# A change to a kernel

A Trainium2 kernel in Tile. Each change is traced through the code before it is run; then its result is given, and at the end why.

## The inputs

From the reference program:

~~~python
D_MODEL = 1024
BATCH = 1
SEQ = 256
DEPTH = 1
HEAD_DIM = 64
GRID_W = 64
NA_HEADS = 8
NA_WIN_ROWS = 8
NA_WIN_COLS = 16
NA_QCOL_BLOCK = 16
NA_KCOL_BLOCK = NA_QCOL_BLOCK + NA_WIN_COLS
DIL_CONFIGS = ((128, 1), (512, 4), (2048, 16))
DIL_HEADS_PER_GROUP = 4
DIL_N_GROUPS = len(DIL_CONFIGS)
DIL_QBLOCK = 64
ROT_DIM = HEAD_DIM // 4
ROPE_THETA = 500000.0
NA_WIDTH = NA_HEADS * HEAD_DIM
DIL_WIDTH = DIL_N_GROUPS * DIL_HEADS_PER_GROUP * HEAD_DIM
DIL_OUT_WIDTH = DIL_HEADS_PER_GROUP * HEAD_DIM
IN_WIDTH = 3 * NA_WIDTH + 3 * DIL_WIDTH + 2 * D_MODEL
PEER_HEADS = 8
PEER_NKEYS = 128
PEER_NEXPERTS = PEER_NKEYS * PEER_NKEYS
PEER_QDIM = 256
PEER_TOPK = 16
PEER_CHUNK = 256
PLE_DIM = 256
RMS_EPS = 1e-6
N_META = 16
EPS = 1e-6
SB_HEADS = 8
SB_HEAD_DIM = D_MODEL // 16
SB_WIDTH = SB_HEADS * SB_HEAD_DIM
SB_BLOCK = 128
GLA_HEADS = 4
GLA_DV = D_MODEL // 8
GLA_DK = GLA_DV // 2
GLA_WIDTH = GLA_HEADS * GLA_DV
GLA_KW = GLA_HEADS * GLA_DK
GLA_GATE_RANK = 16
def setup_inputs(seed=0):
    out = dict(first_inputs(seed))
    for name, value in second_inputs(seed + 1).items():
        if name != "x":
            out[name + "_2"] = value
    return out
def setup_inputs(seed=0):
    import zlib
    import numpy as np
    out = dict(_drawn_inputs(seed))
    spreads = {}
    factors = {'qk_norm_dil': 2.736,
     'norm_ple': 3.172,
     'b_gate_up_2': 2.716,
     'sb_norm_g_2': 9.507,
     'gla_norm_g_2': 16.177,
     'norm2_g_2': 9.083,
     'norm_f_g_2': 8.279}
    for name, (base, spread) in spreads.items():
        noise = np.random.default_rng([zlib.crc32(name.encode()), seed]).standard_normal(out[name].shape)
        drawn = base * np.exp(spread * noise) if base else spread * noise
        out[name] = jnp.asarray(drawn.astype(out[name].dtype))
    for name, factor in factors.items():
        out[name] = (out[name] * factor).astype(out[name].dtype)
    return out
~~~

## The kernel

This version passes the check below. Parts that the changes do not touch are left out, as marked.

~~~python
from contextlib import ExitStack
import numpy as np
import concourse.bass as bass
import concourse.tile as tile
from concourse import mybir
F32 = mybir.dt.float32
F32R = mybir.dt.float32r
F16 = mybir.dt.float16
BF16 = mybir.dt.bfloat16
U32 = mybir.dt.uint32
AF = mybir.ActivationFunctionType
OP = mybir.AluOpType
AX = mybir.AxisListType
NEG = -1.0e30
EPS = 1e-6
TILES = 2
META = 16
LEVELS = 7
GSCALE = 2.0 ** 15
CST = {}
def _columns():
    off, table = 0, {}
    for name, n in (("ident", 128), ("norm_mix", 8), ("norm_ffn", 8), ("norm_ple", 8), ("norm1", 8),
                    ("norm2", 8), ("norm_o", 8), ("b_gate", 2), ("na_q", 1), ("na_k", 1), ("dil_q", 64),
                    ("dil_k", 64), ("cos", 16), ("sin", 16), ("vmask", 8), ("kmask", 32)):
# ... lines 26 to 35 left out
def mixed(lists):
    return [step for steps in zip(*lists) for step in steps]
def _arrays(a):
    f = np.float32
    def col(g):
        return np.ascontiguousarray(np.asarray(g, f).reshape(-1, 128).T)
    def bcast(g):
        return np.ascontiguousarray(np.broadcast_to(np.asarray(g, f).reshape(1, -1), (128, g.size)))
    def moving(w, nk=4, width=256):
        k, n = w.shape
        w = np.asarray(w, f).reshape(k // (128 * nk), nk, 128, n // width, width)
        return np.ascontiguousarray(w.transpose(3, 0, 2, 1, 4)).reshape(-1, 128, 1024)
# ... lines 48 to 94 left out
    def put(dst, name, v):
        s, e = COLS[name]
        dst[:, s:e] = np.asarray(v, f).reshape(128, e - s)
    put(cst, "ident", np.eye(128))
    for name, src in (("norm_mix", "norm_mix"), ("norm_ffn", "norm_ffn"), ("norm_ple", "norm_ple"),
                      ("norm1", "norm1_g_2"), ("norm2", "norm2_g_2")):
        put(cst, name, col(a[src]))
    put(cst, "norm_o", np.concatenate([col(a["sb_norm_g_2"]), col(a["gla_norm_g_2"])], axis=1))
# ... lines 103 to 116 left out
    after = p[:, None] >= p[None, :]
# ... lines 118 to 123 left out
    before = p[:, None] < p[None, :]
# ... lines 125 to 130 left out
        half = 1 << i
        same = p[:, None] // (2 * half) == p[None, :] // (2 * half)
        lev[:, i] = same & (p[:, None] % (2 * half) < half) & (p[None, :] % (2 * half) >= half)
    lev[:, LEVELS] = np.eye(128)
    put(cst2, "gla", lev)
    o["cst2"] = cst2
    return o
def both(parts, k, s=slice(None)):
    t = parts[k // 4]
    return t[:, 0, k % 4, s], t[:, 1, k % 4, s]
class Kernel:
    RAW, AHEAD = 4, 2
    def __init__(self, tc, d, out):
        self.tc, self.nc, self.d, self.out = tc, tc.nc, d, out
        self.tasks, self.done, self.late, self.unsquared = [], set(), False, []
        self.extra = lambda: None
        self.other_table = True
    def c(self, name):
        s, e = COLS[name]
        return self.cst[:, s:e]
    def bank(self):
        return self.ps.tile([128, 512], F32, tag="bank", name="bank")
    def start(self, gen):
        self.tasks.append(gen)
    def tick(self):
        for g in list(self.tasks):
            if next(g, self) is self:
                self.tasks.remove(g)
        self.extra()
        self.second_parts()
    def until(self, *names):
        while not all(n in self.done for n in names):
            self.tick()
    def drain(self):
        while self.tasks:
            self.tick()
    def launch(self, gens, every, *needs):
        while not all(n in self.done for n in needs):
            yield
        for g in gens:
            self.start(g)
            for _ in range(every):
                yield
    def log_exp(self):
        if self.other_table:
            self.nc.scalar.preload_act_table_set("natural_log_exp_and_others")
        self.other_table = False
    def curve(self, out, src, func, **kw):
        self.nc.scalar.activation(out, src, func, **kw)
        self.other_table = True
    def stream(self, units):
        self.units, self.raws, self.parts, self.pending = units, [], {}, []
        self.n_load = self.n_split = self.n_used = 0
    def load_ahead(self):
        while self.n_load < min(self.n_split - len(self.pending) + self.RAW, len(self.units)):
            t = self.stream_pool.tile([128, 1024], F32, tag="raw", name="raw", bufs=self.RAW)
            self.nc.sync.dma_start(t, self.units[self.n_load])
            self.raws.append(t)
            self.n_load += 1
    def split_ahead(self, upto):
        while self.n_split < min(upto, len(self.units)):
            self.second_parts()
            self.load_ahead()
            raw = self.raws[self.n_split]
            parts = [self.stream_pool.tile([128, 1024], F32R, tag=n, name=n, bufs=self.AHEAD + 1)
                     for n in ("hi", "lo")]
            self.nc.scalar.activation(parts[0], raw, AF.Copy)
            self.parts[self.n_split] = parts
            self.pending.append((raw, *parts))
            self.raws[self.n_split] = None
            self.n_split += 1
    def second_parts(self):
        while self.pending:
            raw, hi, lo = self.pending.pop()
            self.nc.vector.tensor_tensor(lo, raw, hi.bitcast(F32), op=OP.subtract)
            self.load_ahead()
    def unit(self, k, ahead=AHEAD):
        i = self.n_used
        self.second_parts()
        self.split_ahead(i + 1 + ahead)
        self.n_used += 1
        return tuple(t.rearrange("p (k n) -> p k n", k=k) for t in self.parts.pop(i))
    def split(self, hi, lo, src):
        self.nc.scalar.activation(hi, src, AF.Copy)
        self.nc.vector.tensor_tensor(lo, src, hi.bitcast(F32), op=OP.subtract)
    def mm3(self, out, l, r, start, stop):
        mm = self.nc.tensor.matmul
        mm(out, l[0], r[0], start=start, stop=False)
        mm(out, l[0], r[1], start=False, stop=False)
        mm(out, l[1], r[0], start=False, stop=stop)
    def refined(self, y, v):
        nc = self.nc
        t = self.small.tile(list(v.shape), F32, tag=f"newton{v.free_size()}", name="newton")
        nc.vector.tensor_tensor(t, y, y, op=OP.mult)
        nc.vector.tensor_tensor(t, t, v, op=OP.mult)
        nc.vector.tensor_scalar(t, t, -0.5, 1.5, op0=OP.mult, op1=OP.add)
        nc.vector.tensor_tensor(y, y, t, op=OP.mult)
    def rsqrt(self, v, y):
        self.nc.scalar.activation(y, v, AF.Ln)
        self.nc.scalar.activation(y, y, AF.Exp, scale=-0.5)
    def squares(self, tt, half):
        junk = self.work.tile([128, 512], BF16, tag="junk", name="junk", bufs=1)
        self.nc.scalar.activation(junk, self.x[:, tt, 512 * half:512 * (half + 1)], AF.Square,
                                  accum_out=self.ss[:, half, tt:tt + 1])
    def scales(self, tts=slice(0, TILES)):
        nc = self.nc
        self.all_squares()
        self.log_exp()
        yield
        v, y = self.v[:, tts], self.y[:, tts]
        nc.vector.tensor_tensor(v, self.ss[:, 0, tts], self.ss[:, 1, tts], op=OP.add)
        nc.vector.tensor_scalar(v, v, 1.0 / 1024, EPS, op0=OP.mult, op1=OP.add)
        self.rsqrt(v, y)
        yield
        self.refined(y, v)
        self.done.add("y")
    def all_squares(self):
        while self.unsquared:
            self.squares(*self.unsquared.pop(0))
    def start_scales(self):
        self.done -= {"y", "spread"}
        self.start(self.scales())
    def spread_scales(self, dst):
        nc = self.nc
        while "y" not in self.done:
            yield
        diag = self.work.tile([128, 4, 128], F32, tag="row4", name="diag", bufs=2)[:, :TILES]
        for tt in range(TILES):
            nc.vector.tensor_scalar(diag[:, tt], self.c("ident"), self.y[:, tt:tt + 1], None, op0=OP.mult)
        yield
        b = self.bank()[:, :256]
        nc.tensor.matmul(b, self.ones, diag.rearrange("p i t -> p (i t)"), start=True, stop=True)
        yield
        nc.scalar.activation(dst, b, AF.Copy)
        self.done.add("spread")
    def pool(self, name, side=None):
        return self.tc.alloc_tile_pool(name=name, bufs=1, side=side, reuse_waits="tile")
    def turn(self, jobs, gain, parts):
        nc = self.nc
        banks = [self.chunks_t(h, half) for h, half, _ in jobs]
        yield
        scaled = []
        for (h, half, cols), b in zip(jobs, banks):
            t = self.work.tile([128, 4, 128], F32, tag="row4", name="turned", bufs=2)[:, :, :b.shape[2]]
            self.gained(t, b, gain, half)
            scaled.append(t)
        for (h, half, cols), t in zip(jobs, scaled):
            nc.scalar.activation(parts[half][:, 0, :, cols], t, AF.Copy)
        yield
        for (h, half, cols), t in zip(jobs, scaled):
            self.second(parts, half, cols, t)
    def chunks_t(self, h, half):
        rows = h.shape[0]
        b = self.bank().rearrange("p (c t) -> p c t", c=4)[:, :, :rows]
        for k in range(4):
            c = 128 * (4 * half + k)
            self.nc.tensor.transpose(b[:, k], h[:, c:c + 128], self.c("ident")[:rows, :rows])
        return b
    def gained(self, dst, b, gain, half):
        self.nc.vector.tensor_tensor(dst, b, gain[:, 4 * half:4 * half + 4, None].to_broadcast(list(b.shape)),
                                     op=OP.mult)
    def second(self, parts, half, cols, src):
        self.nc.vector.tensor_tensor(parts[half][:, 1, :, cols], src, parts[half][:, 0, :, cols].bitcast(F32),
                                     op=OP.subtract)
    def aim(self, gain, parts, off=0):
        self.target = (gain, parts, off)
    def turn_x(self, half):
        gain, parts, off = self.target
        return self.turn([(self.x[:, tt], half, slice(off + 128 * tt, off + 128 * (tt + 1)))
                          for tt in range(TILES)], gain, parts)
    def turn_last(self):
        for _ in self.turn_x(1):
            pass
    def project_n(self, ht, off, banks, extra=None):
        for u in range(2):
            w = self.unit(4)
            for i in range(len(banks)):
                for k in range(4):
                    kk = 4 * u + k
                    if i < TILES:
                        s = slice(off + 128 * i, off + 128 * (i + 1))
                        l = both(ht, kk, s)
                    else:
                        l = both(extra, kk)
                    self.mm3(banks[i], l, (w[0][:, k], w[1][:, k]), kk == 0, kk == 7)
            self.tick()
    def project_t(self, ht, out):
        w = self.unit(8)
        for k in range(8):
            self.mm3(out, (w[0][:, k], w[1][:, k]), both(ht, k), k == 0, k == 7)
        self.tick()
    def begin_t(self, ht, outs):
        w = [self.unit(8, self.AHEAD - 1 - i) for i in range(2)]
        for ks in (range(4), range(4, 8)):
            for (hi, lo), out in zip(w, outs):
                for k in ks:
                    self.mm3(out, (hi[:, k], lo[:, k]), both(ht, k), k == 0, k == 7)
                if self.late:
                    self.turn_last()
                    self.late = False
            self.tick()
        self.split_ahead(self.n_used + self.AHEAD)
    def evacuated(self, dst, src, func=AF.Copy, scale=1.0, name=None):
        self.nc.scalar.activation(dst, src, func, scale=scale)
        self.done.add(name)
        return
        yield
    def add_to_x(self, tt, half, src):
        xs = self.x[:, tt, 512 * half:512 * (half + 1)]
        self.nc.vector.tensor_tensor(xs, xs, src, op=OP.add)
        self.unsquared.append((tt, half))
    def turned(self, half):
        yield
        yield from self.turn_x(half)
        yield
        self.all_squares()
    def out_project(self, m):
        for half in range(2):
            banks = [self.bank() for _ in range(TILES)]
            for j in range(2):
                self.project_n(m, 0, [b[:, 256 * j:256 * (j + 1)] for b in banks])
            for tt in range(TILES):
                self.add_to_x(tt, half, banks[tt])
            if half == 0:
                self.start(self.turned(half))
        self.drain()
        self.late = True
    def first_mixer(self):
        nc, small = self.nc, self.small
        ident = self.c("ident")
        pool = self.pool("mix1")
        gate = pool.tile([128, 16, 256], F32, name="gate")
        oh = pool.tile([128, 6, 256], F32R, name="oh")
        ol = pool.tile([128, 6, 256], F32R, name="ol")
        spread = pool.tile([128, 256], F32, name="spread")
        lasting, pool = pool, self.pool("attend")
        work = pool
        bias = pool.tile([128, 8, 2, 256], F32, name="bias")
        dmask = pool.tile([128, 2, 768], F32, name="dmask")
        na = [pool.tile([128, 4, 256], F32, name=f"na{i}") for i in range(2)]
        dil = [pool.tile([128, 6, 256], F32, name=f"dil{i}") for i in range(2)]
        vna = pool.tile([128, 2, 8, 128], F32, name="vna")
        vdil = pool.tile([128, 2, 12, 128], F32, name="vdil")
        gqk = pool.tile([128, 1], F32, name="gqk")
        nc.gpsimd.memset(vna, 0.0)
        nc.gpsimd.memset(vdil, 0.0)
        ht = self.ht
        self.start_scales()
        self.start(self.spread_scales(spread))
        def load_masks():
            for h in range(8):
                nc.scalar.dma_start(bias[:, h].rearrange("p q k -> p (q k)"), self.d["na_bias"][:, 512 * h:512 * (h + 1)])
                yield
            nc.scalar.dma_start(dmask.rearrange("p q k -> p (q k)"), self.d["dil_mask"])
        self.start(load_masks())
        nc.vector.scalar_tensor_tensor(gqk, self.c("na_q"), 0.125, self.c("na_k"), op0=OP.mult, op1=OP.mult)
        def heads(banks, kind, parts, name):
            xn = work.tile([128, 2, 8, 64], F32, tag="xn", name="xn", bufs=2)
            sq = work.tile([128, 2, 8, 64], F32, tag="sq", name="sq", bufs=1)
            v = small.tile([128, 2, 8], F32, tag="hv", name="hv")
            y = small.tile([128, 2, 8], F32, tag="hy", name="hy")
            while "y" not in self.done:
                yield
            for tt in range(TILES):
                b8 = banks[tt].rearrange("p (h d) -> p h d", d=64)
                y1 = self.y[:, tt:tt + 1]
                nc.scalar.activation(sq[:, tt], b8, AF.Square, scale=y1)
                nc.vector.tensor_scalar(xn[:, tt], b8, y1, None, op0=OP.mult)
            yield
            nc.vector.tensor_reduce(v, sq, AX.X, OP.add)
            nc.vector.tensor_scalar(v, v, 1.0 / 64, EPS, op0=OP.mult, op1=OP.add)
            yield
            self.rsqrt(v, y)
            yield
            self.refined(y, v)
            for tt in range(TILES):
                nc.vector.tensor_tensor(xn[:, tt], xn[:, tt], y[:, tt, :, None].to_broadcast([128, 8, 64]),
                                        op=OP.mult)
            if kind == "dil":
                yield
                for tt in range(TILES):
                    ab = work.tile([128, 2, 8, 16], F32, tag="rot", name="rot", bufs=2)
# ... lines 413 to 440 left out
        def values(banks, dst, n, name):
            for tt in range(TILES):
                v = banks[tt][:, :64 * n].rearrange("p (h d) -> p h d", d=64)
                for r in range(2):
                    nc.scalar.activation(dst[:, tt, r:n:2, 64 * r:64 * (r + 1)], v[:, r:n:2], AF.Copy,
                                         scale=self.y[:, tt:tt + 1])
            self.done.add(name)
            return
            yield
        def scaled(s, den):
            for qt in range(2):
                nc.vector.tensor_scalar(s[:, qt], s[:, qt], den[:, qt:qt + 1], None, op0=OP.mult)
        outs = {}
        def na_head(h):
# ... lines 455 to 461 left out
            s = work.tile([128, 2, 256], F32, tag="s", name="s", bufs=2)
            m = small.tile([128, 2], F32, tag="m", name="m")
            den = small.tile([128, 2], F32, tag="den", name="den")
# ... lines 465 to 481 left out
            pt = work.tile([128, 2, 256], F32, tag="pt", name="pt", bufs=3)
# ... lines 483 to 493 left out
        def dil_head(hh):
# ... lines 495 to 503 left out
            s = work.tile([128, 2, 768], F32, tag="sd", name="sd", bufs=2)
            m = small.tile([128, 2, 2], F32, tag="md", name="md")
            den = small.tile([128, 2], F32, tag="den", name="den")
# ... lines 507 to 520 left out
            for step in range(5):
                yield
                if 1 <= step < 4:
                    pts[step - 1] = work.tile([128, 2, 256], F32, tag="pt", name="pt", bufs=3)
# ... lines 525 to 548 left out
        def gated(nb, b):
            nc.vector.tensor_tensor(gate[:, nb], b, spread, op=OP.mult)
            self.done.add(f"gate{nb}")
            return
            yield
        def attention():
            yield from self.launch([na_head(h) for h in range(8)], 2, "qa", "ka", "va")
            yield from self.launch([dil_head(h) for h in range(4)], 3, "qd", "kd", "qkd", "vd", "vd2")
        self.start(attention())
        for item in plan:
# ... lines 559 to 574 left out
        def weighed_na(u, b):
            g = gate[:, 2 * u:2 * u + 2]
            nc.vector.tensor_tensor(g, g, b, op=OP.mult)
            return
            yield
        def weighed_dil(n0, b):
            gd = gate[:, 8 + n0:10 + n0]
            nc.vector.tensor_tensor(gd, gd, b, op=OP.mult)
            nc.vector.tensor_tensor(gd, gd, gate[:, n0:n0 + 2], op=OP.add)
            half, at = divmod(n0, 4)
            self.split(merged[half][:, 0, at:at + 2], merged[half][:, 1, at:at + 2], gd)
            return
            yield
# ... lines 588 to 599 left out
        merged = [pool.tile([128, 2, 4, 256], F32R, name=f"m{i}") for i in range(2)]
# ... lines 601 to 616 left out
    BY_SCALAR = 2
    FILL_Q, FILL_U, QUIET = 1.4, 1.2, 2
    GROUPS_BY = 122
    def peer(self, gain, keys, sides_apart, aim, prefetch):
        nc, work = self.nc, self.work
        ident = self.c("ident")
        pool = self.pool("peer")
        ga = pool.tile([128, 128, 256], F32, name="ga")
        flat = ga.rearrange("p b t -> p (b t)")
        side = self.pool("picked", "right")
        i1t, i2t = [side.tile([128, 256], F32, name=f"i{i}t") for i in (1, 2)]
        pack = side.tile([128, 256, 2], F16, name="pack")
        top = [flat.shape[1]]
        def scratch(n):
            top[0] -= n
            return flat[:, top[0]:top[0] + n]
        self.log_exp()
        kt = scratch(keys.shape[1])
        nc.scalar.dma_start(kt, keys)
        ht = self.ht
        rows = flat[:, 2048:4096].rearrange("p (i d) -> p i d", i=2)
        turned = flat[:, 4096:6144].rearrange("p (g c t) -> p g c t", g=4, c=4)
        def rescaled():
            while "y" not in self.done:
# ... lines 641 to 646 left out
            for half in range(2):
                banks = [self.chunks_t(rows[:, tt], half) for tt in range(TILES)]
                yield
                for tt in range(TILES):
                    self.gained(turned[:, 2 * half + tt], banks[tt], gain, half)
            self.done.add("rows")
        def replaced():
            jobs = [(half, slice(128 * tt, 128 * (tt + 1)), turned[:, 2 * half + tt])
                    for half in range(2) for tt in range(TILES)]
            for half, cols, t in jobs:
                nc.scalar.activation(ht[half][:, 0, :, cols], t, AF.Copy)
                self.second(ht, half, cols, t)
# ... lines 659 to 663 left out
        def run(budget):
            while fill and budget > 0:
                cost, fn = fill.pop(0)
                fn()
                budget -= cost
# ... lines 669 to 715 left out
        def group(g):
            o2 = side.tile([128, 4, 128], F16, tag="o2", name="o2", bufs=2)
            o1 = work.tile([128, 4, 128], F32, tag="row4", name="o1", bufs=2)
            n = self.BY_SCALAR
            if n:
                away = side.tile([128, n, 128], F16, tag="away", name="away", bufs=1)
# ... lines 722 to 746 left out
        def activated(pair, b):
            s = slice(2 * pair, 2 * pair + 2)
            t0 = 4 * state["groups"]
            if t0 < 256:
                self.curve(ga[:, s, t0:], b[:, :, t0:], AF.Gelu)
            if t0:
                self.curve(b[:, :, :t0], b[:, :, :t0], AF.Gelu)
                nc.vector.tensor_tensor(ga[:, s, :t0], ga[:, s, :t0], b[:, :, :t0], op=OP.mult)
            state["blocks"] = 2 * pair + 2
            return
            yield
# ... lines 758 to 784 left out
        def weigh(i, at=0, n=4):
            a = weights[i] = self.ht[i % 2]
            self.split(a[:, 0, at:at + n], a[:, 1, at:at + n], ga[:, 4 * i + at:4 * i + at + n])
        def add_rows(blk, v, tt, halves):
            i, j = divmod(blk, 4)
            s = slice(128 * tt, 128 * (tt + 1))
            for ai, vi in ((0, 0), (0, 1), (1, 0)):
                for n in halves:
                    nc.tensor.matmul(acc[tt][n], weights[i][:, ai, j, s], v[vi][:, n],
                                     start=blk == 0 and ai == 0 and vi == 0, stop=blk == 127 and ai == 1)
        for at in range(4):
# ... lines 796 to 815 left out
        for at, (tt, n) in enumerate(order):
# ... lines 817 to 829 left out
    def top_k(self, score, scratch, i1t, i2t, pack):
# ... lines 831 to 844 left out
        def best(dst, idx, src):
            return [
                (0.2, lambda: nc.vector.max(dst[:, 0:8], src)),
                (0.2, lambda: nc.vector.max_index(idx[:, 0:8], dst[:, 0:8], src)),
                (0.2, lambda: nc.vector.match_replace(src, dst[:, 0:8], src, low)),
                (0.2, lambda: nc.vector.max(dst[:, 8:16], src)),
                (0.2, lambda: nc.vector.max_index(idx[:, 8:16], dst[:, 8:16], src)),
            ]
        def listed(tt, j):
            return best(v[:, tt, j], ix[:, tt, j], score[:, tt, j])
        def sums(tt, part):
            v2 = v[:, tt].rearrange("p (h s) k -> p h s k", s=2)
            a, nb, c = ((slice(0, 3), 16, slice(0, 48)), (slice(3, 16), 4, slice(48, 100)))[part]
            na = a.stop - a.start
            nc.vector.tensor_tensor(cand[:, tt, :, c].rearrange("p h (a b) -> p h a b", a=na),
                                    v2[:, :, 0, a, None].to_broadcast([128, 8, na, nb]),
                                    v2[:, :, 1, None, 0:nb].to_broadcast([128, 8, na, nb]), op=OP.add)
        def places(tt, side):
            src = ix[:, tt].rearrange("p (h s) k -> p h s k", s=2)[:, :, side, :, None]
            nc.scalar.activation(spread[:, tt, side], src.to_broadcast([128, 8, 16, 16]), AF.Copy)
        def unpacked():
            nc.vector.tensor_copy(t, pos)
            nc.vector.tensor_scalar(flag, t, 47.5, None, op0=OP.is_gt)
            for i, (op, n) in enumerate(((OP.logical_shift_right, 4), (OP.bitwise_and, 15),
                                         (OP.logical_shift_right, 2), (OP.bitwise_and, 3))):
                nc.vector.tensor_scalar(ints[i], pos, n, None, op0=op)
        def places_of(side):
            less = (9.0, 0.0)[side]
            nc.vector.scalar_tensor_tensor(t, ints[2 + side], less, ints[side], op0=OP.subtract, op1=OP.subtract)
            nc.vector.tensor_tensor(t, t, flag, op=OP.mult)
            nc.vector.tensor_tensor(ab[side], t, ints[side], op=OP.add)
        def found(tt, side):
            w = ab[side].rearrange("p (t h k) -> p t h k", t=2, h=8)[:, tt, :, None, :].to_broadcast([128, 8, 16, 16])
            io = self.iota16[:, None].to_broadcast([128, 8, 16, 16])
            nc.vector.tensor_tensor(eq[side], w, io, op=OP.is_equal)
        def taken(tt, side):
            nc.vector.tensor_tensor(eq[side], eq[side], spread[:, tt, side], op=OP.mult)
        def added(tt, side):
            e = eq[side]
            for n in (8, 4, 2):
                nc.vector.tensor_tensor(e[:, :, 0:n], e[:, :, 0:n], e[:, :, n:2 * n], op=OP.add)
            nc.vector.tensor_tensor(chosen[side].rearrange("p (t h k) -> p t h k", t=2, h=8)[:, tt],
                                    e[:, :, 0], e[:, :, 1], op=OP.add)
        def exps():
            g = chosen[2].rearrange("p (t h k) -> p t h k", t=2, h=8)
            nc.vector.tensor_tensor(g, sc, sc[:, :, :, 0:1].to_broadcast([128, 2, 8, 16]), op=OP.subtract)
            self.log_exp()
            for tt in range(TILES):
                nc.scalar.activation(g[:, tt], g[:, tt], AF.Exp, scale=self.y[:, tt:tt + 1])
        def gates():
            g = chosen[2].rearrange("p (j k) -> p j k", k=16)
            den = self.small.tile([128, 16], F32, tag="gden", name="gden")
            nc.vector.tensor_reduce(den, g, AX.X, OP.add)
            nc.vector.reciprocal(den, den)
            nc.vector.tensor_tensor(g, g, den[:, :, None].to_broadcast([128, 16, 16]), op=OP.mult)
        def turning():
            yield
            banks = []
            for tt in range(TILES):
                b = self.bank().rearrange("p (j t) -> p j t", j=4)
                for j in range(3):
                    nc.tensor.transpose(b[:, j], chosen[j][:, 128 * tt:128 * (tt + 1)], self.c("ident"))
                banks.append(b)
            yield
            for tt, b in enumerate(banks):
                ts = slice(128 * tt, 128 * (tt + 1))
                nc.scalar.activation(i1t[:, ts], b[:, 0], AF.Copy)
                nc.scalar.activation(i2t[:, ts], b[:, 1], AF.Copy)
                nc.scalar.activation(pack[:, ts, 1], b[:, 2], AF.Copy, scale=GSCALE)
                nc.vector.scalar_tensor_tensor(pack[:, ts, 0], b[:, 2], GSCALE, pack[:, ts, 1],
                                               op0=OP.mult, op1=OP.subtract)
            self.done.add("chosen")
        def selected():
            every = [(tt, side) for side in range(2) for tt in range(TILES)]
            ops = [(0.6, lambda tt=tt, part=part: sums(tt, part)) for part, tt in every]
            for h in range(0, 8, 2):
                ops.extend(mixed([best(sc[:, tt, h + k], pos.rearrange("p (t h k) -> p t h k", t=2, h=8)[:, tt, h + k],
                                       cand[:, tt, h + k]) for tt in range(TILES) for k in range(2)]))
                ops.append((0.0, lambda i=h // 2: places(*every[i])))
            ops += [(0.3, exps), (1.4, unpacked), (0.8, lambda: places_of(0)), (0.8, lambda: places_of(1)), (0.8, gates)]
            for tt, side in every:
                ops += [(1.2, lambda tt=tt, side=side, step=step: step(tt, side)) for step in (found, taken, added)]
            ops.append((0.1, lambda: self.start(turning())))
            return ops
        return listed, selected
    def ready_side(self):
        self.side = self.pool("side", "right")
        self.p_parts = [self.side.tile([128, 2, 256], F32R, name=n) for n in ("ph", "pl")]
        pt = self.work.tile([128, 4, 128], F32, tag="row4", name="ptr", bufs=2)
        self.nc.scalar.dma_start(pt.rearrange("p k t -> p (k t)"), self.d["pT"])
        yield
        pt = pt.rearrange("p (k a) t -> p k (a t)", k=2)
        self.split(*self.p_parts, pt)
    def side_input(self):
        nc = self.nc
        ht = self.ht
        self.lasting = self.pool("mixer")
        pool = self.pool("gated")
        ph, pl = self.p_parts
        pw = pool.tile([128, 2, 1024], F32, name="pw")
        self.start_scales()
        self.start(self.ready_mixer(pool))
        for u in range(2):
            w = self.unit(2)
            for tt in range(TILES):
                b = self.bank()
                s = slice(128 * tt, 128 * (tt + 1))
                for k in range(2):
                    self.mm3(b, (ph[:, k, s], pl[:, k, s]), (w[0][:, k], w[1][:, k]), k == 0, k == 1)
                if u == 0 and tt == 1 and self.late:
                    self.start(self.turn_x(1))
                    self.late = False
                self.tick()
                self.start(self.evacuated(pw[:, tt, 512 * u:512 * (u + 1)], b))
        self.until("y")
        self.aim(self.c("norm1"), self.mixer_x, META)
        def gated(half, banks):
            s = slice(512 * half, 512 * (half + 1))
            for tt in range(TILES):
                g = pool.tile([128, 512], F32, tag="sg", name="sg", bufs=2)
                self.curve(g, banks[tt], AF.Sigmoid, scale=self.y[:, tt:tt + 1])
                nc.vector.tensor_tensor(banks[tt], g, pw[:, tt, s], op=OP.mult)
                self.add_to_x(tt, half, banks[tt])
        for half in range(2):
            banks = [self.bank() for _ in range(TILES)]
            for j in range(2):
                self.project_n(ht, 0, [b[:, 256 * j:256 * (j + 1)] for b in banks])
            gated(half, banks)
            if half == 0:
                self.start(self.turned(half))
        self.drain()
        self.late = True
        pool.release()
        self.side.release()
    def ready_mixer(self, passing):
        nc, pool = self.nc, self.lasting
        self.mixer_x = [pool.tile([128, 2, 4, 272], F32R, name=f"mx{i}") for i in range(2)]
        c2 = pool.tile([128, N_CST2], F32, name="c2")
        rc = {}
        for name in ("tri", "metatri", "sel", "ones", "neg"):
            s, e = COLS[name]
            rc[name] = pool.tile([128, e - s], F32R, name="r_" + name)
        rc["ident"] = pool.tile([128, 128], F32R, name="rident")
        w_up = pool.tile([META, 256], F32, name="w_up")
        mss = pool.tile([META, 2], F32, name="mss")
        meta = passing.tile([META, 1024], F32, name="meta")
        mrow = passing.tile([META, 1024], F32, name="mrow")
        nc.scalar.dma_start(meta, self.d["meta"])
        nc.scalar.dma_start(c2, self.d["cst2"])
        nc.scalar.dma_start(w_up, self.d["w_up"])
        def k2(name):
            s, e = COLS[name]
            return c2[:, s:e]
        self.mixer = (rc, k2, w_up)
        yield
        yield
        nc.scalar.activation(mrow, meta, AF.Square, accum_out=mss[:, 0:1])
        nc.vector.tensor_scalar(mss[:, 0:1], mss[:, 0:1], 1.0 / 1024, EPS, op0=OP.mult, op1=OP.add)
        self.rsqrt(mss[:, 0:1], mss[:, 1:2])
        yield
        self.refined(mss[:, 1:2], mss[:, 0:1])
        nc.vector.tensor_scalar(mrow, meta, mss[:, 1:2], None, op0=OP.mult)
        yield
        for half in range(2):
            yield from self.turn([(mrow, half, slice(0, META))], self.c("norm1"), self.mixer_x)
            yield
        for name in ("tri", "metatri", "sel", "ones", "neg"):
            nc.vector.tensor_copy(rc[name], k2(name))
        nc.vector.tensor_copy(rc["ident"], self.c("ident"))
    def second_mixer(self):
        nc = self.nc
        pool = work = self.main = self.pool("mix2")
        rc, k2, w_up = self.mixer
        ht = self.mixer_x
        repeated = [t[:, :, :, 0:128] for t in self.ht]
        glr = pool.tile([META, 272], F32, name="glr")
        gq = pool.tile([128, 2, 272], F32, name="gq")
        gk = pool.tile([128, 2, 272], F32, name="gk")
        sq = pool.tile([128, 4, 256], F32, name="sq_t")
        sk = pool.tile([128, 4, 272], F32, name="sk_t")
        cum = pool.tile([128, 2, 272], F32, name="cum")
        sv = pool.tile([128, 2, 512], F32, name="sv")
        gv = pool.tile([128, 2, 512], F32, name="gv")
        gr = pool.tile([128, 2, 512], F32, name="gr")
        svm = pool.tile([128, 8, 64], F32, name="svm")
        gvm = pool.tile([META, 512], F32, name="gvm")
        cat = pool.tile([128, 2, 1024], F32, name="cat")
        spread = pool.tile([128, 272], F32, name="spread")
        nc.gpsimd.memset(spread[:, :META], 1.0)
        self.start_scales()
        self.start(self.spread_scales(spread[:, META:]))
        def repeat_meta():
            for half in range(2):
                for part in range(2):
                    src = ht[half][:, part, :, None, 0:META].bitcast(F32)
                    nc.vector.tensor_copy(repeated[half][:, part].rearrange("p k (h j) -> p k h j", h=8),
                                          src.to_broadcast([128, 4, 8, META]))
                yield
        self.start(repeat_meta())
        def decay():
            while "glr" not in self.done:
                yield
            y = pool.tile([128, 2, 272], F32, name="decay_y", tag="sq", bufs=2)
            e = pool.tile([128, 2, 272], F32, name="decay_e", tag="sq", bufs=2)
            bs = [self.bank()[:, :272] for _ in range(2)]
            for j in range(2):
                nc.tensor.matmul(bs[j], w_up[:, 128 * j:128 * (j + 1)], glr, start=True, stop=True)
            yield
            for j in range(2):
                nc.vector.tensor_scalar(y[:, j], bs[j], self.c("b_gate")[:, j:j + 1], None, op0=OP.add)
            nc.vector.scalar_tensor_tensor(e, y, -1.0, y, op0=OP.mult, op1=OP.max)
            yield
            nc.scalar.activation(e, e, AF.Exp, scale=-1.0)
            nc.scalar.activation(e, e, AF.Ln, bias=1.0)
            yield
            nc.vector.scalar_tensor_tensor(y, y, 0.0, e, op0=OP.min, op1=OP.subtract)
            for j in range(2):
                for s, n in ((0, META), (META, 128), (META + 128, 128)):
                    nc.vector.tensor_tensor_scan(cum[:, j, s:s + n], self.ones[:, :n], y[:, j, s:s + n], 0.0,
                                                 op0=OP.mult, op1=OP.add)
            self.done.add("cum")
        def scaled(dst, name, b, scale=1.0, off=0, rows=128):
            while "spread" not in self.done:
                yield
            nc.vector.scalar_tensor_tensor(dst, b[:rows, off:], scale, spread[:rows, off:], op0=OP.mult, op1=OP.mult)
            self.done.add(name)
        def features(*args):
            b = self.bank()[:, :272]
            self.project_t(ht, b)
            self.start(scaled(*args[:2], b, *args[2:]))
        self.start(decay())
        first = [self.bank()[:, :272] for _ in range(2)]
        self.begin_t(ht, first)
        self.start(scaled(glr, "glr", first[0], rows=META))
        self.start(scaled(gq[:, 0], "gq0", first[1], 0.125))
        features(gq[:, 1], "gq1", 0.125)
        for j in range(2):
            features(gk[:, j], f"gk{j}")
        self.start(self.linear(pool, k2, gq, gk, gv, gvm, gr, cum, cat))
        self.start(self.stick(pool, k2, rc, rc["ident"], sq, sk, sv, svm, cat))
        for j in range(4):
            features(sq[:, j], f"sq{j}", 0.125, META)
            features(sk[:, j], f"sk{j}")
        def rows(what, dst, banks):
            for tt in range(TILES):
                act = self.curve if what == "gr" else nc.scalar.activation
                act(dst[:, tt], banks[tt], AF.Silu if what == "gr" else AF.Copy, scale=self.y[:, tt:tt + 1])
            if what == "sv":
                nc.vector.tensor_tensor(svm, banks[2].rearrange("p (h d) -> p h d", h=8),
                                        self.c("vmask")[:, :, None].to_broadcast([128, 8, 64]), op=OP.mult)
            elif what == "gv":
                nc.scalar.activation(gvm, banks[2][:META], AF.Copy)
            else:
                self.log_exp()
            self.done.add(what)
            return
            yield
        for what, dst in (("sv", sv), ("gv", gv), ("gr", gr)):
            banks = [self.bank() for _ in range(2 if what == "gr" else 3)]
            for j in range(2):
                self.project_n(ht, META, [b[:, 256 * j:256 * (j + 1)] for b in banks], repeated)
            self.start(rows(what, dst, banks))
        self.drain()
        parts = [t[:, :, :, 0:256] for t in ht]
        for half in range(2):
            for _ in self.turn([(cat[:, tt], half, slice(128 * tt, 128 * (tt + 1))) for tt in range(TILES)],
                               self.c("norm_o"), parts):
                pass
        self.aim(self.c("norm2"), self.ht)
        self.out_project(parts)
        pool.release()
        self.lasting.release()
    def head_norm(self, src, dst, heads):
        nc = self.nc
        n = 512 // heads
        sq = self.main.tile([128, heads, n], F32, tag="sq", name="sq", bufs=2)
        v = self.small.tile([128, heads], F32, tag=f"nv{heads}", name="nv")
        y = self.small.tile([128, heads], F32, tag=f"ny{heads}", name="ny")
        s = src.rearrange("p (h d) -> p h d", h=heads)
        nc.scalar.activation(sq, s, AF.Square)
        yield
        nc.vector.tensor_reduce(v, sq, AX.X, OP.add)
        nc.vector.tensor_scalar(v, v, 1.0 / n, EPS, op0=OP.mult, op1=OP.add)
        yield
        self.rsqrt(v, y)
        yield
        self.refined(y, v)
        nc.vector.tensor_tensor(dst.rearrange("p (h d) -> p h d", h=heads), s,
                                y[:, :, None].to_broadcast([128, heads, n]), op=OP.mult)
    def stick(self, pool, k2, rc, rident, sq, sk, sv, svm, cat):
        nc, work = self.nc, pool
        mm = nc.tensor.matmul
        sv4 = sv.rearrange("p t (h d) -> p t h d", h=8)
        ats = [pool.tile([128, 3, 128], F32, name=f"at{h}") for h in range(8)]
        am = pool.tile([128, 256], F32, name="am")
        kbd = pool.tile([128, 4, 8, META], F32, name="kbd")
        def softplus(z, n, mask, out):
            e = work.tile([128, n], F32, tag=f"e{n}", name="e3", bufs=2 if mask is not None else 1)
            sp = work.tile([128, n], F32, tag=f"sp{n}", name="sp", bufs=2 if mask is not None else 1)
            hi = work.tile([128, n], F32R, tag=f"sph{n}", name="sph", bufs=2 if mask is not None else 1)
            lo = work.tile([128, n], F32R, tag=f"spl{n}", name="spl", bufs=2 if mask is not None else 1)
# ... lines 1146 to 1155 left out
        def meta_keys():
# ... lines 1157 to 1162 left out
            def products(dst, start, stop):
                for a in range(4):
                    mm(dst, kbd[:, a].rearrange("p h j -> p (h j)"), sq[:, a], start=start and a == 0,
                       stop=stop and a == 3, skip_group_check=True)
            products(z, True, True)
            yield
            parts = []
            yield from softplus(z, 256, None, parts)
            yield
            while state["heads"] < 8:
# ... lines 1173 to 1179 left out
        def head(h):
# ... lines 1181 to 1188 left out
            parts = []
            yield from softplus(z, 384, k2("below"), parts)
            yield
            for part in parts:
# ... lines 1193 to 1237 left out
    def linear(self, pool, k2, gq, gk, gv, gvm, gr, cum, cat):
        nc, work = self.nc, pool
        mm = nc.tensor.matmul
        s16 = 1.0 / 16.0
# ... lines 1242 to 1246 left out
        attn = [pool.tile([128, 4, 128], F32, name=f"attn{i}") for i in range(2)]
        for t in attn:
            nc.gpsimd.memset(t, 0.0)
        last = pool.tile([128, 2, 1], F32, name="last")
        qb = pool.tile([128, 2, 256], F32, name="qb")
        qm = pool.tile([128, 2, 256], F32, name="qm")
        k7 = pool.tile([128, 2, 128], F32, name="k7")
        km = pool.tile([128, 2, META], F32, name="km")
        s01 = pool.tile([128, 4, 128], F32, name="s01")
        sm = pool.tile([META, 4, 256], F32, name="sm")
        state = {"levels": 0}
        def level(i):
            if i < LEVELS:
                half = 1 << i
                x = work.tile([128, 2, 256], F32, tag="x", name="x", bufs=3)
                e = work.tile([128, 2, 256], F32, tag="xe", name="xe", bufs=2)
                def cut(t):
                    return t.rearrange("p a (n w) -> p a n w", w=2 * half)
# ... lines 1265 to 1288 left out
        while not all(n in self.done for n in ("cum", "gq0", "gq1", "gk0", "gk1")):
# ... lines 1290 to 1343 left out
    def ready_finish(self):
        self.side = self.pool("side", "right")
        self.norm_f = self.side.tile([128, 1024], F32, name="norm_f")
        self.nc.scalar.dma_start(self.norm_f, self.d["normf"].to_broadcast([128, 1024]))
        return
        yield
    def finish_tile(self, tt):
        nc = self.nc
        ends = [self.work.tile([128, 512], F32, tag="row4", name="end", bufs=2) for _ in range(2)]
        steps = self.scales(slice(tt, tt + 1))
        next(steps)
        for half in range(2):
# ... lines 1356 to 1362 left out
        for half in range(2):
            s = slice(512 * half, 512 * (half + 1))
            nc.sync.dma_start(self.out[128 * tt:128 * (tt + 1), s], ends[half])
    STAGES = ("mix1", "peer1", "ple", "mix2", "peer2")
    def stage_units(self, name):
        d = self.d
        names = {"mix1": ("w_qkv", "w_gates", "w_bna", "w_bdil", "w_out"), "peer1": ("w_q1", "u1", "v1"),
                 "ple": ("w_ple", "w_pg"), "mix2": ("w2_t", "w2_n", "w_out2"), "peer2": ("w_q2", "u2", "v2")}[name]
        return [d[n][i] for n in names for i in range(d[n].shape[0])]
    def build(self, stages=STAGES):
        nc, tc, d = self.nc, self.tc, self.d
        with ExitStack() as ctx:
            ctx.enter_context(tc.manual_schedule())
            const = ctx.enter_context(tc.tile_pool(name="const", bufs=1))
            self.stream_pool = ctx.enter_context(tc.tile_pool(name="stream", bufs=2))
            self.small = ctx.enter_context(tc.tile_pool(name="small", bufs=2))
            self.work = ctx.enter_context(tc.tile_pool(name="work", bufs=1))
            self.ps = ctx.enter_context(tc.tile_pool(name="ps", bufs=8, space=bass.MemoryType.PSUM))
            self.x = const.tile([128, TILES, 1024], F32, name="x")
# ... lines 1382 to 1385 left out
            self.cst = const.tile([128, N_CST], F32, name="cst")
            nc.scalar.dma_start(self.cst, d["cst"])
            self.ht = [const.tile([128, 2, 4, 256], F32R, name=f"ht{i}") for i in range(2)]
            self.ones = const.tile([128, 128], F32, name="all_ones")
            self.iota = const.tile([128, 128], F16, name="iota")
            self.ss = const.tile([128, 2, TILES], F32, name="ss")
            self.v = const.tile([128, TILES], F32, name="ms")
            self.y = const.tile([128, TILES], F32, name="y")
            self.iota16 = const.tile([128, 16, 16], F16, name="iota16")
# ... lines 1395 to 1405 left out
            if stages[0] == "mix2":
                self.lasting = self.pool("mixer")
                passing = self.pool("passing")
                self.start(self.ready_mixer(passing))
                self.drain()
                passing.release()
                self.aim(self.c("norm1"), self.mixer_x, META)
            else:
                self.aim(self.c(gains[stages[0]]), self.ht)
# ... lines 1415 to 1437 left out
def kernel(**inputs):
    import concourse.bacc as bacc
    from concourse.bass_utils import run_bass_kernel_spmd
    arrays = _arrays({k: np.asarray(v) for k, v in inputs.items()})
    nc = bacc.Bacc("TRN2", target_bir_lowering=False, num_devices=1)
    feed, d = {}, {}
    for name, a in arrays.items():
        feed[f"in_{name}_dram"] = a
        d[name] = nc.dram_tensor(f"in_{name}_dram", a.shape, mybir.dt.from_np(a.dtype), kind="ExternalInput").ap()
    out = nc.dram_tensor("out_0_dram", (256, 1024), F32, kind="ExternalOutput").ap()
# ... lines 1448 to 1452 left out
~~~

## The check

Each version is built for the chip and then run in the instruction-level simulator with its race detector on. The run must end, and the outputs must be finite and agree with the reference within bounds. A version can fail by a data race, a semaphore race, a deadlock, NaN or inf, wrong values, a read of memory that it has not written, or a refusal by the build. The simulator fills memory that was never written with NaN and refuses most reads of bytes that still belong to an earlier tile. Tile gives a tile its slot at its first write; tiles of one tag take their slots in the order in which the code first writes them, while other ready work may be reordered; a deadlock over slots is found when the kernel is built.

## Change 1, to the kernel above

~~~diff
--- before.py
+++ after.py
@@ -265,13 +265,13 @@
         self.done.add("spread")
     def pool(self, name, side=None):
         return self.tc.alloc_tile_pool(name=name, bufs=1, side=side, reuse_waits="tile")
-    def turn(self, jobs, gain, parts):
+    def turn(self, jobs, gain, parts, work=None):
         nc = self.nc
         banks = [self.chunks_t(h, half) for h, half, _ in jobs]
         yield
         scaled = []
         for (h, half, cols), b in zip(jobs, banks):
-            t = self.work.tile([128, 4, 128], F32, tag="row4", name="turned", bufs=2)[:, :, :b.shape[2]]
+            t = (work or self.work).tile([128, 4, 128], F32, tag="row4", name="turned", bufs=2)[:, :, :b.shape[2]]
             self.gained(t, b, gain, half)
             scaled.append(t)
         for (h, half, cols), t in zip(jobs, scaled):
@@ -999,14 +999,16 @@
         yield
         yield
         nc.scalar.activation(mrow, meta, AF.Square, accum_out=mss[:, 0:1])
+        yield
         nc.vector.tensor_scalar(mss[:, 0:1], mss[:, 0:1], 1.0 / 1024, EPS, op0=OP.mult, op1=OP.add)
         self.rsqrt(mss[:, 0:1], mss[:, 1:2])
         yield
         self.refined(mss[:, 1:2], mss[:, 0:1])
         nc.vector.tensor_scalar(mrow, meta, mss[:, 1:2], None, op0=OP.mult)
         yield
+        yield
         for half in range(2):
-            yield from self.turn([(mrow, half, slice(0, META))], self.c("norm1"), self.mixer_x)
+            yield from self.turn([(mrow, half, slice(0, META))], self.c("norm1"), self.mixer_x, passing)
             yield
         for name in ("tri", "metatri", "sel", "ones", "neg"):
             nc.vector.tensor_copy(rc[name], k2(name))
~~~

### Trace

1. Hunks in order.
   - `turn` gains `work=None`.
   - Its `turned` tile (`[128,4,128]` F32, tag `row4`, bufs=2) comes from `work or self.work`.
   - In `ready_mixer`, one `yield` goes between the Square that fills `mss[:, 0:1]` and the `tensor_scalar` on it.
   - Another `yield` goes before the half loop.
   - The two meta `turn` calls pass `passing`, which is pool `gated` in `side_input`. Slots of `row4` in `gated` are new; PSUM tag `bank` is used at later ticks.

2. Ticks in `side_input`. `start_scales` is queued first, then `ready_mixer`. The `for u`/`for tt` loops tick four times. Tick 1: tiles and DMAs of `ready_mixer`. Tick 2: only a yield. Tick 3: Square. Tick 4: `tensor_scalar` and `rsqrt`. `scales` marks `y` on tick 3, so `until("y")` adds none. Each `project_n` ticks twice: 5, 6, 7, 8 for half 0. Tick 5: `refined` and `mrow`. Tick 6: empty. Tick 7: transposes of meta half 0. Tick 8: `gained` and Copy. Then comes `gated(0)`. Tick 9: `second`, then the loop's yield. Tick 10: transposes of half 1. Tick 11: `gained`, Copy. Tick 12: `second`. Tick 13, in `drain`: the `rc` copies.

3. Can anything touch `mss` across the new yield? Only `ready_mixer` names it; Square's accumulator writes 16 partitions of column 0 and `tensor_scalar` reads the same [16,1]. It is ScalarE to VectorE, with Tile tracking the dependence. Closed.

4. Does `rsqrt` meet a foreign table after the delay? It calls no `log_exp` itself. `scales` called it on tick 1, and the first `curve` with Sigmoid is in `gated(0)`, after tick 8. Ln and Exp are on tick 4, and what lies between is Copy, Square and the Ln and Exp of `scales` on tick 2. The Trainium skill (ScalarE: Activation LUTs) puts cheap functions such as copy in every set, and says a back end pass loads a set where one is needed. Closed.

5. Does `mrow` change before the transposes? It is written by Square as junk (tick 3), then by `tensor_scalar` from `meta` (tick 5), and is read on ticks 7 and 10. No other writer exists. The tile is [16,1024]; `chunks_t` gives `b` as [128,4,16].

6. Is the `turned` tile whole where read? `[:, :, :16]` is written by `gained`, then read by the Copy and by `second` through the same slice. VectorE has one PSUM input there, `b`, beside the gain in SBUF. Legal.

7. Slot order of `row4`, where a deadlock could arise. `turned(0)` starts after `gated(0)`: tick 9 its yield, tick 10 `chunks_t` twice, tick 11 two `gained` tiles, tick 12 two `second` calls. `ready_mixer` stands earlier in `tasks`. On tick 11 the meta tile is written first, then the two tiles of x, while meta's `second` comes on tick 12. With one ring of two, the third tile would wait for a VectorE read that stands behind it. Now the meta tile is in `gated`'s own ring: half 0 takes one slot, half 1 the other. The ring in `self.work` carries only the two x tiles. The earlier `turn_x(1)` runs on ticks 2, 3 and 4, with its last reads before the next use. Closed by the `passing` argument.

8. PSUM: on tick 10 two project banks, one meta bank and two x banks are live, five of eight. On tick 7, two and one. The `pw` banks are evacuated by tick 5. No wait turns backward.

9. `mixer_x` overlap: meta writes columns 0:16, `turned(0)` writes 16:272 through `off + 128 * tt`. Disjoint. `self.aim` is set before `turned(0)` is created; `turn_x(1)`, bound earlier, took the old target when called. Closed.

10. Lifetime: is `gated` alive on tick 12? `pool.release()` follows `self.drain()`, which ends every task, and tile reuse waits come from `reuse_waits="tile"`. `mix2` reads `rc` and `mixer_x` only later.

11. Space: growth is 2 × 2048 = 4096 bytes in `gated`. The visible load is `pw` 8192, `sg` 4096, `meta` and `mrow` 8192, beside `mixer_x` 17408 and the constants. The `peer` stage holds a `ga` of 131072 bytes over the same base pools. The full sum cannot be formed, as `N_CST2` is left out, but the margin looks large.

12. The left-out lines of `build` cover only stage order and how `passing` is used from `mix2`; the call there releases after `drain` too.

13. Weighing: no fault found. The riskiest new access is the meta tile live across tick 11 beside two x tiles, closed by its separate ring in `passing`. The values computed are unchanged. The forecast is a pass.

Verdict before the run: it passes the check (chance of passing: 92 in 100).

### Result

The version passed the check.

## Why change 1 passed

A near version deadlocked:

~~~text
DeadlockException: Deadlock detected!
Tile turned_11963 (needed by I-11964, InstTensorTensor from kernel.py::290) is waiting for a slot of tag 'row4' of pool 'work' (bufs=2); all of that tag's slots are held by turned_11958, turned_11961.
Tile raw_11968 (needed by I-11969, InstDMACopy from kernel.py::187) is waiting for a slot of tag 'raw' (without tag= or offset=, a tile's tag is its name) of pool 'stream' (bufs=4); all of that tag's slots are held by raw_11810, raw_11843, raw_11884, raw_11929.
If the tiles on a line above must be live at the same time, raise bufs= for their tag or give some of them another tag.
  line 1450, in kernel: with tile.TileContext(nc) as tc:
~~~

From that version to this one:

~~~diff
--- before.py
+++ after.py
@@ -266,5 +266,5 @@
     def pool(self, name, side=None):
         return self.tc.alloc_tile_pool(name=name, bufs=1, side=side, reuse_waits="tile")
-    def turn(self, jobs, gain, parts):
+    def turn(self, jobs, gain, parts, work=None):
         nc = self.nc
         banks = [self.chunks_t(h, half) for h, half, _ in jobs]
@@ -272,5 +272,5 @@
         scaled = []
         for (h, half, cols), b in zip(jobs, banks):
-            t = self.work.tile([128, 4, 128], F32, tag="row4", name="turned", bufs=2)[:, :, :b.shape[2]]
+            t = (work or self.work).tile([128, 4, 128], F32, tag="row4", name="turned", bufs=2)[:, :, :b.shape[2]]
             self.gained(t, b, gain, half)
             scaled.append(t)
@@ -1009,5 +1009,5 @@
         yield
         for half in range(2):
-            yield from self.turn([(mrow, half, slice(0, META))], self.c("norm1"), self.mixer_x)
+            yield from self.turn([(mrow, half, slice(0, META))], self.c("norm1"), self.mixer_x, passing)
             yield
         for name in ("tri", "metatri", "sel", "ones", "neg"):
~~~

The tightest place is the tick on which `ready_mixer` turns meta half 1 while `turned(0)` turns x. `ready_mixer` stands earlier in `tasks`, so its `gained` comes first, then two `gained` for x. Only on the next tick do the `second` calls read the three tiles for the last time.

In the near version all three came from `row4` of `work`, with bufs=2. The message says `turned_11963`, needed by `I-11964`, an InstTensorTensor, waits while `turned_11958` and `turned_11961` hold both slots. Likely these are the meta tile, the first x tile and, waiting, the second. The freeing `second` reads stand behind the blocked `gained` in VectorE's order, which `tc.manual_schedule()` in `build` fixes as the code writes it. The wait for `raw_11968` is likely a consequence, since later weight splits also need VectorE.

Here `(work or self.work).tile(` with the last argument `passing` places the meta tile in pool `gated`, in its own two slots. The x pair then fits the `row4` ring of `work`. The deciding rule, from the message, is that tiles live together need enough `bufs` for their tag. The added yields stand in both versions and change no value; `gated` outlives the tiles because `self.drain()` precedes `pool.release()`.

On a chip. No chip run of this version is shown, and a pass in the simulator leaves that open.

The trace in hindsight. The forecast was right. Step 7 decided it: three tiles live at once, two slots, the freeing read behind the blocked write. The near run's message bears this out. The tick count of step 2 recounts correctly, with meta half 1 and x both in `gained` on tick 11, as do the five banks of step 8 and the 4096 bytes of step 11.

Step 12 is false: "The left-out lines of `build` cover only stage order and how `passing` is used". The use of `passing`, its `drain` and its `release` are printed, and what the left-out lines hold cannot be stated. Step 11 left the full sum open because `N_CST2` is not printed; the result settles that doubt about space.

To carry over. When yields shift a generator task against another that shares a tile tag, lay out both tasks tick by tick and count the tiles live before the first releasing read against `bufs`. Where one task's tile moves to another pool, check that the pool outlives its last read.
